# A change to a kernel

A Trainium2 kernel in raw Bass. Each change is traced through the code before it is run; then its result is given, and at the end why.

## The inputs

From the reference program:

~~~python
D_MODEL = 2048
BATCH = 1
SEQ = 256
DEPTH = 2
N_A = DEPTH // 2
N_B = DEPTH - N_A
A_QK_DIM = 128
A_V_DIM = 2 * A_QK_DIM
A_HEADS = D_MODEL // A_V_DIM
A_WIDTH = A_HEADS * A_V_DIM
B_HEAD_DIM = 128
B_HEADS = D_MODEL // B_HEAD_DIM
B_WIDTH = B_HEADS * B_HEAD_DIM
BLOCK = 128
NEG = -1e30
EPS = 1e-5
DN_ALPHA = (2.0 * DEPTH) ** 0.25
DN_BETA = (8.0 * DEPTH) ** -0.25
DEPTH_2 = 1
GRID_W = 64
CTX_LEN = 256
N_MIXERS = 2
S5_GROUP = 16
S5_GROUPS = D_MODEL // S5_GROUP
S5_STATE = 64
S5_DT_MIN = 0.001
S5_DT_MAX = 0.1
HG_HEADS = 16
HG_DK = D_MODEL // HG_HEADS
HG_DV = D_MODEL // HG_HEADS
HG_CHUNK = 32
MLP_HIDDEN = 4 * D_MODEL
NORM_EPS = 1e-6
_drawn_inputs = setup_inputs
def setup_inputs(seed=0):
    out = dict(first_inputs(seed))
    for name, value in second_inputs(seed + 1).items():
        if name != "x":
            out[name + "_2"] = value
    return out
def setup_inputs(seed=0):
    import zlib
    import numpy as np
    out = dict(_drawn_inputs(seed))
    spreads = {}
    factors = {'b_mod': 5.731,
     'a_lam_q1': 7.892,
     'a_lam_k1': 8.0,
     'a_lam_q2': 8.0,
     'a_lam_k2': 6.597,
     'a_subln_g': 25.873,
     'kv_b_mod': 8.0,
     'ctx_2': 83.456,
     'c_ctx_2': 158.848,
     'norm_mix_pre_2': 3.799,
     'norm_mix_post_2': 4.011,
     'norm_mlp_pre_2': 3.584,
     'norm_mlp_post_2': 4.133,
     's5_a_re_2': 200.0,
     's5_a_im_2': 3.732,
     's5_log_dt_2': 4.764,
     's5_b_re_2': 4.348,
     's5_b_im_2': 4.294,
     's5_c_re_2': 4.315,
     's5_c_im_2': 4.269}
    for name, (base, spread) in spreads.items():
        noise = np.random.default_rng([zlib.crc32(name.encode()), seed]).standard_normal(out[name].shape)
        drawn = base * np.exp(spread * noise) if base else spread * noise
        out[name] = __import__('jax').numpy.asarray(drawn.astype(out[name].dtype))
    for name, factor in factors.items():
        out[name] = (out[name] * factor).astype(out[name].dtype)
    return out
~~~

## The kernel

This version passes the check below. Parts that the changes do not touch are left out, as marked.

~~~python
import math
from contextlib import ExitStack
import concourse.bass as bass
from concourse import mybir
F32 = mybir.dt.float32
F32R = mybir.dt.float32r
ALU = mybir.AluOpType
ACT = mybir.ActivationFunctionType
AX = mybir.AxisListType.X
MUL, ADD, SUB, MAX, MIN = ALU.mult, ALU.add, ALU.subtract, ALU.max, ALU.min
D = 2048
KT = 16
# ... lines 13 to 19 left out
GA, GD, GC, GM, GV = (0, 1, 2), (0, 1, 2, 3), (5, 6), (4,), (0, 1, 2, 3, 5, 6)
GL, GT, GO = (0, 1), (2, 3), (2, 3, 5, 6)
class Turns:
    def __init__(self):
        self.at, self.turn, self.had = {}, {}, {}
    def use(self, key, group, dmas=1):
        k = self.turn.get(group, 0)
        self.turn[group] = k + 1
        place = group[k % len(group)]
        self.had[place] = self.had.get(place, 0) + dmas
        self.at[key] = (place, self.had[place])
class Order:
    def __init__(self, sems):
        self.sems, self.n, self.own = sems, {}, None
    def up(self, name):
        self.n[name] = self.n.get(name, 0) + 1
        self.own = (self.sems[name], self.n[name])
        return self.sems[name], 1
# ... lines 38 to 56 left out
N_PRE, NT, NG = 12, 5, 4
# ... lines 58 to 61 left out
FRONT = [(kind, 0, p) for kind in ("wout0", "q", "g", "k", "v", "wout1") for p in range(4)]
GLU = [(kind, 0, p) for p in range(4) for kind in ("value", "gate")]
MLP = [(kind, g, p) for g in range(4) for kind in ("in", "out") for p in range(4)]
STEPS = FRONT + GLU + MLP
N_Q, N_K, N_W1, N_GLU, N_MLP, NS = 4, 12, 20, len(FRONT), len(FRONT) + len(GLU), len(STEPS)
# ... lines 67 to 82 left out
OPERAND = {"pre": 0, N_Q: 1, N_K: 2, N_GLU: 3, N_MLP: 4}
# ... lines 84 to 88 left out
def tables():
    ring, bank = Turns(), Turns()
# ... lines 91 to 117 left out
    for i in range(3):
        bank.use(("cols", i), GA)
    for j in range(8):
        mod(j)
        if j == 4:
            bank.use(("lam",), GA)
# ... lines 124 to 153 left out
    for t in range(21):
        if 0 <= t - 5 < 16:
            bank.use(("ao", t - 5), GC)
        if 0 <= t - 4 < 16:
            bank.use(("at", t - 4), GT)
# ... lines 159 to 164 left out
    for layer in range(2):
        for k in range(8) if layer == 0 else (7,):
            bank.use(("oT", layer, k), (GO, GA)[layer])
        for n in (range(0, N_W1), range(N_W1, N_GLU))[layer]:
            if n in (N_Q, N_K):
                for k in range(8):
                    bank.use(("xt", STEPS[n][0], k), GA)
            if n == N_K:
                bank.use(("zf",), GC)
            step(n)
# ... lines 175 to 184 stand in the diff
            if 0 <= t - 2 < 32:
                bank.use(("ft", t - 2), GT)
            if t < 32:
                bank.use(("fs", t), GL)
            if t in MOD_AT_B:
                mod(MOD_AT_B[t])
            if t in GATE_AT:
                bank.use(("bc", "m1g", GATE_AT[t]), GC)
            if t in TURN_AT_B:
                bank.use(("oT", 1, TURN_AT_B[t]), GT)
# ... lines 195 to 208 left out
    for n in range(N_GLU, NS):
# ... lines 210 to 213 left out
        if n == N_MLP - 1:
            for k in range(8):
                bank.use(("xt", "mlp", k), GA)
    return ring, bank
def build(nc, A, out):
    ctx = ExitStack()
    with ctx:
        ring_t, bank_t = tables()
        names = ["rows", "x", "ctx", "hc", "kk", "lam", "sub", "b", "c", "ar", "ai", "dt", "ms0", "ms1", "cl0", "cl1", "toep", "out", "bcg", "bcb",
                 "zf", "x_out", "x_back", "te0", "te1", "te2", "te3", "st0", "st1", "st2", "p0", "p1", "p2", "p3", "x1",
# ... lines 224 to 230 stand in the diff
        LANDED = [ctx.enter_context(nc.semaphore(f"ring{i}_landed")) for i in range(NSLOT)]
        FILLED = [ctx.enter_context(nc.semaphore(f"bank{i}_filled")) for i in range(7)]
        EMPTIED = [ctx.enter_context(nc.semaphore(f"bank{i}_emptied")) for i in range(7)]
        def landed(*key):
            i, n = ring_t.at[key]
            return LANDED[i], 16 * n
        def filled(*key):
            i, n = bank_t.at[key]
            return FILLED[i], n
        def emptied(*key):
            i, n = bank_t.at[key]
            return EMPTIED[i], n
        def fill(*key):
            return FILLED[bank_t.at[key][0]], 1
        def bank(*key):
            return banks[bank_t.at[key][0]]
        sb = lambda name, n: ctx.enter_context(nc.sbuf_tensor(name, [128, n], F32))
        sbr = lambda name, n: ctx.enter_context(nc.sbuf_tensor(name, [128, n], F32R))
        plain = ExitStack()
# ... lines 250 to 256 stand in the diff
        MODC = sb("MODC", 416)
        st = sb("st", 256)
        cpad = sb("cpad", 512)
        ROWS = sb("mod_rows", 512)
        first = ctx.enter_context(ExitStack())
        sb1 = lambda name, n: first.enter_context(nc.sbuf_tensor(name, [128, n], F32))
        AR = sb1("arena", 28672)
        LT = sb1("LT", 2 * 128 * 17)
        L1, L2 = LT[:, 0:2304], LT[:, 2304:4352]
        MSB = sb1("MSB", 2048)
# ... lines 267 to 271 left out
        first.close()
        second = ExitStack()
        second.enter_context(nc.sbuf_tensor("x_turn", [128, 4096], F32))
        AH, AL, AW = (second.enter_context(nc.sbuf_tensor(n_, [128, 4096], F32R)) for n_ in ("att_hi", "att_lo", "att_w_hi"))
        second.close()
        sb("x_stays", 4096)
        y_mlp = sb("y_mlp", 4096)
        N1 = sb("n1", 4096)
        HH, HL, DH, DL = (sbr(n_, 4096) for n_ in ("in_hi", "in_lo", "hid_hi", "hid_lo"))
        WHI = sbr("w_hi", 4096)
        banks = [ctx.enter_context(nc.psum_tensor(f"bank{i}", [128, 512], F32)) for i in range(8)]
# ... lines 283 to 295 left out
        def slot(*key):
            i = ring_t.at[key][0]
# ... lines 298 to 300 left out
        def chunk_lo(*key):
            i = ring_t.at[key][0]
# ... lines 303 to 338 left out
        ctmp = sm[:, 15 * 128 + 48:15 * 128 + 96]
# ... lines 340 to 344 left out
        def mod_acc(j):
            i = DVE_NO[j] % 2
            return MSB[:, 512 * i:512 * i + 512] if j > 47 else (L2[:, 0:512], L1[:, 1536:2048])[i]
        def mod_base(j):
            return MOD_OFF[MOD_OF[MODS[j][0]]] + MODS[j][1]
        def mod_c(j):
            group = MODS[j][0]
            return slice(1, 3) if group == "m2a" else slice(1, 2) if MOD_OF[group] == "m2" else slice(0, 1)
# ... lines 353 to 356 left out
        smt = [sm[:, i * 128:(i + 1) * 128] for i in range(15)]
# ... lines 358 to 361 left out
        L2v = L2[:, :].rearrange("p (r d t) -> p r d t", r=2, t=8)
# ... lines 363 to 374 left out
        GXB = [sm[:, 0:512], reg(R3 + 2560, 512)]
        def stage(pnl):
            i, before = pnl % 3, pnl // 3
            return sm[:, 512 + 512 * i:1024 + 512 * i], f"st{i}", before
        def proj_dst(pnl):
            which, loc = pnl // 8, pnl % 8
            if which < 2:
                return proj_d[which][:, 512 * loc:512 * loc + 512]
            return proj_d[which].rearrange("p (t n) -> p t n", t=2)[:, loc % 2, 512 * (loc // 2):512 * (loc // 2) + 512]
        distm = L1[:, 0:512].rearrange("p (t s) -> p t s", t=2)
        negm = L1[:, 512:1024].rearrange("p (t s) -> p t s", t=2)
        tri = L1[:, 1024:1536].rearrange("p (t s) -> p t s", t=2)
# ... lines 387 to 395 left out
        t_1, t_2 = sm[:, 512:768], sm[:, 768:1024]
# ... lines 397 to 408 left out
        ss_lat, ss_rows = st[:, 48:50], sm[:, 1152:1168].rearrange("p (t q) -> p t q", t=2)
        to_chunk = sm[:, 1168:1424].rearrange("p (s a t c) -> p s a t c", s=2, a=4, t=2)
        of_row = sm[:, 1696:1704]
# ... lines 412 to 418 left out
        lnG0 = [L2[:, 512 * i:512 * i + 512] for i in range(3)] + [L1[:, 1536:2048]]
        q_shift = st[:, 176:192]
        res_tmp = sm[:, 0:512]
        exb = [MSB[:, 0:512], MSB[:, 1024:1536]]
        wk = [L2[:, 512 * i:512 * i + 512] for i in range(3)] + [L1[:, 1536:2048]]
        wk2 = L2[:, 0:1024].rearrange("p (i x) -> p i x", i=4)
        aT_ = MSB[:, 256:1792].rearrange("p (i x) -> p i x", i=6)
        stat, stat2 = st[:, 128:176], st[:, 128:144]
        ssq_a = st[:, 176:192]
        bs = st[:, 208:256].rearrange("p (t c s) -> p t c s", t=2, c=4)
        def a_p(i):
            return wk[i % 4].rearrange("p (c s) -> p c s", c=2)[:, :, 0:128 * (i % 2 + 1)]
        def a_stat(i):
            return stat[:, 8 * (i % 6):8 * (i % 6) + 8]
        def a_av(i):
            return aT_[:, i % 3 * 2:i % 3 * 2 + 2, :].rearrange("p a b -> p (a b)")
        zw = sm[:, 1792:2048].rearrange("p (k n) -> p k n", k=16)
        bf = sm[:, 1024:1040]
# ... lines 437 to 443 stand in the diff
        Y = reg(12288, 4096).rearrange("p (k q g h) -> p k q g h", k=4, q=8, g=8)
        zT = kmaj(4096)
        def toep_at(i):
            return i // 4 + i % 4 // 2 * 2
        def toep_rows(e):
            return reg(16384 + 2048 * e, 2048)
        def gelu_at(q):
            return reg(4096 + 1024 * q, 1024), reg((12288 if q < 2 else 8192) + 1024 * q, 1024)
        def halved(y, f):
            return y.rearrange("p (r v d) -> p v r d", r=2, v=2)[:, :, :, 32 * f:32 * f + 32]
# ... lines 454 to 468 left out
        PW, PG = HL[:, 1152:1152 + 512 * NT], WHI[:, 0:512 * NG]
        yN = y_mlp[:, :].rearrange("p (t n) -> p t n", t=2)
        aN = N1[:, :].rearrange("p (t n) -> p t n", t=2)
        SQ = sm[:, 0:1024]
        exs = [sm[:, 1024 + 512 * j_:1536 + 512 * j_] for j_ in range(2)]
        ones = st[:, 126:127]
        ssq_g, ssq_x = st[:, 128:136], st[:, 8:12]
        diag = [sm[:, 1024 + 128 * t2:1152 + 128 * t2] for t2 in range(2)]
# ... lines 477 to 479 left out
        row_halves = [(t2, slice(1024 * hf, 1024 * hf + 1024)) for t2 in range(2) for hf in range(2)]
# ... lines 481 to 484 left out
        def whi(h):
            at = AW if h < 8 * N_GLU else DL if h < 8 * N_GLU + 4 else WHI
            return at[:, 1024 * (h % 4):1024 * (h % 4) + 1024].rearrange("p (k n) -> p k n", k=2)
# ... lines 488 to 493 left out
        def tile_hi(i):
            at, n = (PW, NT) if i < 16 * N_PRE else (PG, NG)
            return at[:, 512 * (i % n):512 * (i % n) + 512]
# ... lines 497 to 506 left out
        part_of = [key for key in ring_t.at if key[0] == "mod" and key[-1] < 3 and key[1] not in DVE_MOD]
# ... lines 508 to 521 left out
        def sync_program(sp):
            order = list(ring_t.at)
            held = {}
            def place(*key):
                i = ring_t.at[key][0]
# ... lines 527 to 588 left out
            def step(n):
# ... lines 590 to 592 left out
                elif kind == "out":
# ... lines 594 to 596 left out
            for n in range(N_W1):
# ... lines 598 to 606 left out
            for n in range(N_W1, N_GLU):
# ... lines 608 to 626 left out
            for t2 in range(2):
                sp.wait_ge(S["ln"], 3 + t2)
# ... lines 629 to 664 left out
        def gpsimd_program(g):
# ... lines 666 to 676 left out
            g.memset(ident[:, :], 0.0).then_inc(*o.up("pool"))
            g.wait_ge(*o.own)
            g.affine_select(out=ident[:, :], in_=ident[:, :], compare_op=ALU.not_equal, fill=1.0, base=0,
                            pattern=[[-1, 128]], channel_multiplier=1).then_inc(*o.up("ident"))
# ... lines 681 to 683 left out
            g.dma_start(SUBG[:, :], A["a_subln_g"].to_broadcast([128, 256])).then_inc(S["sub"], 16)
# ... lines 685 to 695 left out
            for i, n in enumerate(("a_lam_q1", "a_lam_k1", "a_lam_q2", "a_lam_k2")):
                g.dma_start(lamv[:, 128 * i:128 * i + 128], A[n].to_broadcast([128, 128])).then_inc(S["lam"], 16)
# ... lines 698 to 726 left out
            def masks():
                g.wait_ge(*filled("proj", 15, 1))
                for t2 in range(2):
# ... lines 730 to 738 left out
                    g.memset(tri[:, t2, :], 1.0).then_inc(*o.up("pool"))
# ... lines 740 to 751 left out
            def norm_rows(l):
                g.dma_start(lnB, A["ln_b"][l:l + 1, :].to_broadcast([128, 2048])).then_inc(S["bcb"], 16)
                g.wait_ge(*filled("oT", l, 7))
                if l == 0:
                    g.dma_start(xv, A["x"][0].rearrange("(t p) n -> p t n", p=128)).then_inc(S["x1"], 16)
                    g.dma_start(L2[:, 0:1536], A["ln_g"][0:1, 0:1536].to_broadcast([128, 1536])).then_inc(S["bcg"], 16)
                    g.dma_start(lnG0[3], A["ln_g"][0:1, 1536:2048].to_broadcast([128, 512])).then_inc(S["bcg"], 16)
                else:
                    g.dma_start(lnG, A["ln_g"][1:2, :].to_broadcast([128, 2048])).then_inc(S["bcg"], 16)
            g.wait_ge(S["on"], 8)
            g.dma_start(zw, A["kv_w"][:, 4096:4112].rearrange("(k p) n -> p k n", p=128)).then_inc(S["zf"], 16)
            g.dma_start(bf, A["kv_b_f"].rearrange("(a n) -> a n", a=1).to_broadcast([128, 16])).then_inc(S["zf"], 16)
            norm_rows(0)
            g.wait_ge(S["ln"], 2)
# ... lines 766 to 774 left out
        def scalar_program(a):
# ... lines 776 to 778 left out
            def copy(dst, src, *to):
                return a.copy(dst, src).then_inc(*(to or o.up("act")))
            def empty(*key):
                o.own = emptied(*key)
                return o.own[0], 1
            def own():
                a.wait_ge(*o.own)
# ... lines 786 to 790 left out
            def turned_in(which, dst, acol_, bcol_, n_scol):
                for k2 in range(1, 8, 2):
                    a.wait_ge(*filled("xt", which, k2))
# ... lines 794 to 800 left out
            def bcast(which, dst, *part):
                for q in part or range(4):
                    a.wait_ge(*filled("bc", which, q))
                    copy(dst[:, 512 * q:512 * q + 512], bank("bc", which, q)[:, :], *empty("bc", which, q))
            def to_T(layer, *part):
                for k2 in part or range(8):
                    a.wait_ge(*filled("oT", layer, k2))
                    if layer == 0:
                        a.wait_ge(S["on"], min(2 * k2 + 2, 8))
# ... lines 810 to 904 left out
            def split_in(which, raw_, acol_, bcol_, n_scol, dst, first=8 * NS):
                for k2 in turned_in(which, raw_, acol_, bcol_, n_scol):
                    if k2 > 1:
                        a.wait_ge(*emptied("xt", which, k2 - 3))
# ... lines 909 to 911 left out
                a.wait_ge(*emptied("xt", which, 6))
# ... lines 913 to 931 left out
            def project(pnl):
                which = pnl // 8
# ... lines 934 to 1017 left out
            for t in range(21):
# ... lines 1019 to 1027 left out
                if 0 <= t - 1 < 16:
                    i = t - 1
                    p, s_ = a_p(i), a_stat(i)
                    a.wait_ge(S["amax"], i + 1)
# ... lines 1032 to 1042 left out
            for n in range(N_W1):
# ... lines 1044 to 1048 left out
                elif n == N_K:
                    a.preload_act_table_set(logs)
                    a.wait_ge(*filled("step", N_K - 1, 1))
                    split_in("k", h_raw["k"], sc1, M("kv", 0), 3, AHk)
                    a.wait_ge(S["zt"], 1)
# ... lines 1054 to 1061 left out
            for t in range(35):
                if 0 <= t - 2 < 32:
                    i = t - 2
                    w_ = 128 * (i % 2 + 1)
# ... lines 1066 to 1069 left out
                if 0 <= t - 1 < 32:
                    i = t - 1
                    p, s_ = wk2[:, i % 4, 0:128 * (i % 2 + 1)], stat2[:, 4 * (i % 4):4 * (i % 4) + 4]
                    a.wait_ge(S["fmax"], i + 1)
# ... lines 1074 to 1086 left out
            for t2 in range(2):
                a.wait_ge(S["ln"], 3 + t2)
# ... lines 1089 to 1173 left out
        def vector_program(v):
            o = Order(S)
            def tt(dst, x, y, op, *to):
                return v.tensor_tensor(dst, x, y, op).then_inc(*(to or o.up("dve")))
            def ts(dst, x, s1, s2, o1, o2, *to):
                if s2 is None:
                    return v.tensor_scalar(dst, x, s1, None, o1).then_inc(*(to or o.up("dve")))
                return v.tensor_scalar(dst, x, s1, s2, o1, o2).then_inc(*(to or o.up("dve")))
            def stt(dst, x, s1, y, o1, o2, *to):
                return v.scalar_tensor_tensor(out=dst, in0=x, scalar=s1, in1=y, op0=o1, op1=o2
                                              ).then_inc(*(to or o.up("dve")))
            def copy(dst, src, *to):
                return v.tensor_copy(dst, src).then_inc(*(to or o.up("dve")))
            def recip(dst, src, *to):
                return v.reciprocal(dst, src).then_inc(*(to or o.up("dve")))
            def empty(*key):
                o.own = emptied(*key)
                return o.own[0], 1
            def own():
                v.wait_ge(*o.own)
# ... lines 1194 to 1202 left out
            def turned_in(which, dst, acol_, bcol_):
                for k2 in range(0, 8, 2):
                    v.wait_ge(*filled("xt", which, k2))
# ... lines 1206 to 1226 left out
            def split_in(which, raw_, acol_, bcol_, hi_, dst, n, first=8 * NS):
                for k2 in turned_in(which, raw_, acol_, bcol_):
                    if k2:
                        v.wait_ge(*emptied("xt", which, k2 - 1))
                        in_lo(dst, hi_, raw_, k2 // 2 - 1, n)
                        w_lo(first + k2 // 2 - 1)
                v.wait_ge(*emptied("xt", which, 7))
# ... lines 1234 to 1281 left out
            def finish(n):
# ... lines 1283 to 1297 left out
                elif kind == "g":
                    for j, b in enumerate(bs_):
                        v.wait_ge(S["gsil"], 2 * p + j + 1)
# ... lines 1301 to 1525 left out
            v.wait_ge(S["ident"], 1)
            v.tensor_reduce(mask16[:, 0:16], ident[:, :].rearrange("p (b h) -> p h b", b=8), AX, ADD).then_inc(*o.up("dve"))
# ... lines 1528 to 1626 left out
            ts(even, even, 512.0, None, MUL, None, *o.up("sq_even"))
# ... lines 1628 to 1677 left out
            for t in range(21):
                if 0 <= t - 3 < 16:
                    i = t - 3
                    p, s_ = a_p(i), a_stat(i)
                    v.wait_ge(S["aexp"], i + 1)
# ... lines 1683 to 1687 left out
                    stt(p[:, 0, :], p[:, 1, :], s_[:, 7:8], p[:, 0, :], MUL, ADD, *o.up("amix"))
                if 0 <= t - 4 < 16:
                    i = t - 4
                    w_ = 128 * (i % 2 + 1)
                    v.wait_ge(*filled("at", i))
                    if i > 2:
                        v.wait_ge(*filled("ao", i - 3))
                    copy(a_av(i)[:, 0:w_], bank("at", i)[:, 0:w_], *empty("at", i))
                if 0 <= t - 1 < 16:
                    i = t - 1
                    h, t2 = i // 2, i % 2
                    w_ = 128 * (t2 + 1)
                    p, s_ = a_p(i), a_stat(i)
                    bv = bank("as", i)[:, :].rearrange("p (c s) -> p c s", c=2)[:, :, 0:w_]
                    v.wait_ge(*filled("as", i))
                    if i > 3:
                        v.wait_ge(*filled("at", i - 4))
# ... lines 1705 to 1707 left out
                    stt(p, distm[:, t2, 0:w_].unsqueeze(1).to_broadcast([128, 2, w_]), -(2.0 ** (-(h + 1))), bv, MUL, ADD,
                        *empty("as", i))
                    own()
                    v.tensor_reduce(s_[:, 0:2], p, AX, MAX, negate=True).then_inc(*o.up("amax"))
# ... lines 1712 to 1714 left out
            ts(ssq_a, ssq_a, 1.0 / 256, 1e-5, MUL, ADD, *o.up("var"))
# ... lines 1716 to 1719 left out
            for h in range(9):
                for t2 in range(2 if h < 8 else 0):
                    oh = oN[0][:, t2, 256 * h:256 * h + 256]
                    stt(oh, oh, rs[:, 2 * h + t2:2 * h + t2 + 1], gN[0][:, t2, 256 * h:256 * h + 256], MUL, MUL,
                        *o.up("on" if t2 else "dve"))
# ... lines 1725 to 1727 left out
            def layer_norm(l):
# ... lines 1729 to 1733 left out
                ts(st[:, 4:6], mv[:, :, 1], 1e-5, None, ADD, None, *o.up("var"))
                newton(st[:, 6:8], st[:, 4:6], st[:, 8:10], 2 + l)
                if l == 0:
                    own()
                    for t2 in range(2):
                        ts(xv[:, t2, :], xv[:, t2, :], mv[:, t2, 0:1], st[:, 6 + t2:7 + t2], SUB, MUL, *o.up("xhat"))
# ... lines 1740 to 1742 left out
                for t2 in range(2):
                    for op, sc_, row in ((SUB, mv[:, t2, 0:1], lnG), (MUL, st[:, 6 + t2:7 + t2], lnB)):
                        own()
                        for hf in range(2):
                            cs = slice(1024 * hf, 1024 * hf + 1024)
                            stt(xv[:, t2, cs], xv[:, t2, cs], sc_, row[:, cs], op, MUL if op is SUB else ADD,
                                *o.up("ln" if hf and op is MUL else "dve"))
            v.memset(ones, 1.0).then_inc(*o.up("ones"))
            for n in range(N_W1):
                if n == N_Q:
# ... lines 1753 to 1755 left out
                    stt(sc1, M("m1", 16), 1.0, C("lng"), ADD, MUL)
                    stt(q_shift, M("m1", 16), 1.0, C("lnb"), ADD, MUL)
# ... lines 1758 to 1761 left out
                elif n == N_K:
                    v.wait_ge(*emptied("xt", "q", 7))
                    v.wait_ge(*filled("step", N_K - 1, 1))
                    own()
                    ts(sc1, M("kv", 16), 1.0, None, ADD, None, *o.up("scol"))
                    split_in("k", h_raw["k"], sc1, M("kv", 0), AHk, ALk, N_K)
                    v.wait_ge(*filled("zf"))
                    v.wait_ge(S["zf"], 32)
                    tt(zz, bank("zf")[:, 0:32].rearrange("p (t h) -> p t h", t=2), bf.unsqueeze(1).to_broadcast([128, 2, 16]), ADD,
                       *empty("zf"))
                    own()
                    ts(tz, zz, -1.0, None, MUL, None)
                    own()
                    tt(tz, tz, zz, MIN, *o.up("zt"))
                    ts(lf, zz, 0.0, None, MIN, None)
                    v.wait_ge(S["zl"], 1)
                    own()
                    tt(lf, lf, tz, SUB, *o.up("lf"))
                round_of(n, n in (N_Q - 1, N_W1 - 1))
                if n == N_K - 1:
# ... lines 1782 to 1791 stand in the diff
                    h, t2 = i // 2, i % 2
                    s_ = stat2[:, 4 * (i % 4):4 * (i % 4) + 4]
                    cs = slice(128 * h, 128 * h + 128)
                    v.wait_ge(S["fexp"], i + 1)
                    recip(s_[:, 2:3], s_[:, 1:2])
                    v.wait_ge(*filled("fo", i))
                    own()
                    stt(oN[1][:, t2, cs], bank("fo", i)[:, 0:128], s_[:, 2:3], gN[1][:, t2, cs], MUL, MUL, *empty("fo", i))
                if 0 <= t - 1 < 32:
                    i = t - 1
                    h, t2 = i // 2, i % 2
                    w_ = 128 * (t2 + 1)
                    p, s_ = wk2[:, i % 4, 0:w_], stat2[:, 4 * (i % 4):4 * (i % 4) + 4]
# ... lines 1805 to 1808 left out
                    stt(p, bank("fs", i)[:, 0:w_], FN[:, t2, h:h + 1], negm[:, t2, 0:w_], ADD, ADD, *empty("fs", i))
                    own()
                    v.tensor_reduce(s_[:, 0:1], p, AX, MAX, negate=True).then_inc(*o.up("fmax"))
                if t - 1 in TURN_AT_B:
                    to_T(1, TURN_AT_B[t - 1])
                if t > 30:
                    w_lo(8 * N_W1 + t - 31)
            to_T(1, 7)
            v.tensor_reduce(of_row, ident[:, :].rearrange("p (c q) -> p q c", q=8), AX, ADD).then_inc(*o.up("dve"))
            v.memset(sm[:, 1168:1424], 0.0).then_inc(*o.up("dve"))
            own()
            for t2 in range(2):
                for a_ in range(4):
                    v.tensor_reduce(to_chunk[:, t2, a_, t2, :], ident[:, :].rearrange("p (c q) -> p c q", q=8), AX, ADD
                                    ).then_inc(*o.up("dve"))
            for n in range(N_W1, N_GLU):
# ... lines 1825 to 1828 left out
            for t2 in range(2):
                ts(ss_rows[:, t2, :], of_row, ss_lat[:, t2:t2 + 1], None, MUL, None, *o.up("ss_rows"))
# ... lines 1831 to 1849 left out
            def gelu_cube(q):
                z, e_ = gelu_at(q)
                v.wait_ge(S["gq"], q + 1)
                ts(e_, e_, 0.044715, 1.0, MUL, ADD)
# ... lines 1854 to 1886 left out
            def row_factors(dst, row, squared, spread_, r):
# ... lines 1888 to 1891 left out
                ts(st[:, 2:4], st[:, 2:4], 1.0 / D, 1e-6, MUL, ADD, *o.up("var"))
# ... lines 1893 to 1895 left out
            def add_scaled(src, i):
                t2, cs = row_halves[i]
                stt(xv[:, t2, cs], src[:, t2, cs], st[:, t2:t2 + 1], xv[:, t2, cs], MUL, ADD, *o.up("xres"))
            def x_factor(t2):
                newton(st[:, 12 + t2:13 + t2], st[:, 2 + t2:3 + t2], st[:, 4 + t2:5 + t2], 6 + t2)
                own()
                ts(diag[t2], ident[:, :], st[:, 12 + t2:13 + t2], None, MUL, None, *o.up("xn"))
            def x_var(t2):
                v.wait_ge(S["xsq"], 2 * t2 + 2)
                ts(st[:, 2 + t2:3 + t2], ssq_x[:, 2 * t2:2 * t2 + 1], ssq_x[:, 2 * t2 + 1:2 * t2 + 2], 1.0 / D, ADD, MUL)
                own()
                ts(st[:, 2 + t2:3 + t2], st[:, 2 + t2:3 + t2], 1e-6, None, ADD, None, *o.up("var"))
# ... lines 1908 to 1917 left out
            stt(pcol, M("m2", 64), 1.0, C("mpre"), ADD, MUL, *o.up("scol"))
# ... lines 1919 to 1930 left out
        def tensor_program(p):
            def mm(dst, l_, r_, start, stop):
                return p.matmul(dst, l_, r_, start=start, stop=stop, skip_group_check=True)
            def tr(dst, src, k=128):
                return p.transpose(dst, src, ident[0:k, 0:k])
            said = {}
            def room(*key):
                i = bank_t.at[key][0]
                if i in said:
                    p.wait_ge(*emptied(*said[i]))
                said[i] = key
# ... lines 1942 to 1962 left out
            def mod_part(j, q):
# ... lines 1964 to 1969 left out
                t.then_inc(*(fill("mod", j) if q == 3 else (S["taken"], 1)))
            def turn_scaled():
                for k2 in range(8):
# ... lines 1973 to 1981 left out
                    t.then_inc(*fill(*key))
            def turn_in(which, src, part=range(8)):
                for k2 in part:
# ... lines 1985 to 1991 left out
                    t.then_inc(*fill(*key))
            def to_T(layer, *part):
                for k2 in part or range(8):
                    key = ("oT", layer, k2)
                    if layer == 0:
                        p.wait_ge(S["on"], k2 + 1)
# ... lines 1998 to 2003 left out
                    t.then_inc(*fill(*key))
            def bcast(which, colap, *part):
                for q in part or range(4):
# ... lines 2007 to 2011 left out
                    t.then_inc(*fill("bc", which, q))
            def multiply(n):
# ... lines 2014 to 2019 left out
                for r in range(8):
# ... lines 2021 to 2033 left out
                    if kind in TURNED:
                        for cb in range(4):
# ... lines 2036 to 2041 left out
                            if r == 7 and cb % 2:
                                t.then_inc(*fill("step", n, cb // 2))
                    else:
                        for j in range(2):
# ... lines 2046 to 2050 left out
                            if r == 7:
                                t.then_inc(*fill("step", n, j))
# ... lines 2053 to 2056 left out
            def pre_tile(i):
# ... lines 2058 to 2065 left out
                for b in range(2):
# ... lines 2067 to 2076 left out
                    if k == 15:
                        t.then_inc(*fill("proj", pn, b))
                if k < 15:
                    t.then_inc(S["tile"], 1)
            p.wait_ge(S["ident"], 1)
            p.wait_ge(S["rows"], 16 * len(row_copies))
            for i in range(3):
                m = min(128, ncol - 128 * i)
                room("cols", i)
                tr(bank("cols", i)[:, 0:m], reg(128 * i, 128)[0:m, :], k=m).then_inc(*fill("cols", i))
            p.wait_ge(S["cact"], 2)
            for j in range(8):
# ... lines 2089 to 2092 left out
                if j == 4:
                    p.wait_ge(S["lam_cols"], 1)
                    room("lam")
                    for i, s_ in enumerate((cr, ci, lbr, lbi)):
                        t = tr(bank("lam")[:, 128 * i:128 * i + 128], s_)
                    t.then_inc(*fill("lam"))
            sums(MOD_END["m0s"])
            turn_in(0, x0, range(6, 8))
            def state(i):
# ... lines 2102 to 2104 left out
                room("st", w, i % 8)
                for j in range(4):
                    h = 4 * h4 + j
                    for g2 in range(2):
                        src = craw[:, r_, g2, h, :] if i >= 8 else braw[:, r_, g2, :, h]
                        t = mm(bank("st", w, i % 8)[64 * g2:64 * g2 + 64, 128 * j:128 * j + 128], src, ident[:, :], True, True)
                t.then_inc(*fill("st", w, i % 8))
            def corners(ch):
                clrv, cliv = (y.rearrange("p (d x) -> p d x", d=8) for y in cl_bufs[ch % 2])
                ko = 0 if ch < 8 else 16
                room("kk", ch)
# ... lines 2116 to 2118 left out
                for i in range(8):
                    dst = bv[32 * (i % 4):32 * (i % 4) + 32, i // 4, :]
                    mm(dst, bd[:, i, 0, :], clrv[:, i, ko:ko + 128], True, False)
                    t = mm(dst, bd[:, i, 1, :], cliv[:, i, ko:ko + 128], False, True)
                t.then_inc(*fill("kk", ch))
# ... lines 2124 to 2134 left out
            def u_turn(run, pc):
                a_, e = pc // 2, pc % 2
                at = slice(32 * a_, 32 * a_ + 32)
# ... lines 2138 to 2140 left out
                room("u", run, pc)
                for j in range(16):
                    t = p.transpose(bank("u", run, pc)[:, 32 * j:32 * j + 32], HT[run][at, e, j, :, :].rearrange("p q h -> p (q h)"),
                                    ident[at, at])
                t.then_inc(*fill("u", run, pc))
            def u_sums(run):
                room("ss", run)
                if run == 0:
                    p.wait_ge(S["sq"], 1)
                    p.wait_ge(S["sq_even"], 1)
                    mm(bank("ss", 0)[:, 0:8], sel[:, :], ssu, True, True).then_inc(*fill("ss", 0))
                else:
                    p.wait_ge(S["ss_rows"], 2)
                    for t2 in range(2):
                        t = mm(bank("ss", 1)[:, 0:8], to_chunk[:, t2].rearrange("p a t c -> p (a t c)"), ss_rows[:, t2, :],
                               t2 == 0, t2 == 1)
                    t.then_inc(*fill("ss", 1))
            p.wait_ge(S["acol"], 1)
            p.wait_ge(S["fu"], 1)
            room("fu")
            for b in range(8):
                t = mm(bank("fu")[:, 64 * b:64 * b + 64], spread[:, b, :, :].rearrange("p q h -> p (q h)"), u_cols, True, True)
            t.then_inc(*fill("fu"))
# ... lines 2164 to 2170 left out
            def v_chunk(key, mv, Uv, d0):
                n = mv.shape[1]
                bv = bank(*key)[:, 0:64 * n].rearrange("p (d r c) -> p d r c", r=2, c=32)
                room(*key)
                for dd in range(n):
                    gp = (d0 + dd) % 64
                    for r_ in range(2):
                        for g2 in range(2):
                            t = mm(bv[64 * g2:64 * g2 + 64, dd, r_, :], mv[:, dd, r_, 64 * g2:64 * g2 + 64],
                                   Uv[:, gp + 64 * g2, :], True, True)
                t.then_inc(*fill(*key))
            for b in range(33):
                if b < 32:
                    p.wait_ge(S["blm"], b + 1)
                    for r in range(2):
                        room("bl", b, r)
                        for j in range(4):
                            t = tr(bank("bl", b, r)[:, 128 * j:128 * j + 128], bls[b % 2][r][:, 128 * j:128 * j + 128])
                        t.then_inc(*fill("bl", b, r))
# ... lines 2190 to 2200 left out
            for t_ in range(21):
                if 0 <= t_ - 5 < 16:
# ... lines 2203 to 2206 left out
                    p.wait_ge(*emptied("at", i))
                    room("ao", i)
                    for s in range(t2 + 1):
                        t = mm(bank("ao", i)[:, 0:256], a_av(i)[:, 128 * s:128 * s + 128], vN[0][:, s, 256 * h:256 * h + 256],
                               s == 0, s == t2)
                    t.then_inc(*fill("ao", i))
                if 0 <= t_ - 4 < 16:
                    i = t_ - 4
                    p.wait_ge(S["amix"], i + 1)
                    room("at", i)
                    for s in range(i % 2 + 1):
                        t = tr(bank("at", i)[:, 128 * s:128 * s + 128], wk[i % 4][:, 128 * s:128 * s + 128])
                    t.then_inc(*fill("at", i))
                if t_ < 16:
                    h, t2 = t_ // 2, t_ % 2
                    w_ = 128 * (t2 + 1)
                    room("as", t_)
                    for c in range(2):
                        t = mm(bank("as", t_)[:, 256 * c:256 * c + w_], qT[0][:, 2 * h + c, 128 * t2:128 * t2 + 128],
                               kT[0][:, 2 * h + c, 0:w_], True, True)
                    t.then_inc(*fill("as", t_))
# ... lines 2228 to 2231 left out
            for n in range(N_W1):
# ... lines 2233 to 2237 left out
                elif n == N_K:
                    p.wait_ge(S["ln"], 2)
                    turn_in("k", xv)
                    p.wait_ge(S["zf"], 32)
                    p.wait_ge(*emptied("xt", "k", 6))
                    p.wait_ge(*emptied("xt", "k", 7))
                    room("zf")
                    for t2 in range(2):
                        for k in range(KT):
                            t = mm(bank("zf")[:, 16 * t2:16 * t2 + 16], h_raw["k"][:, k, 128 * t2:128 * t2 + 128], zw[:, k, :],
                                   k == 0, k == KT - 1)
                    t.then_inc(*fill("zf"))
                multiply(n)
                if n in SUMS_AT:
# ... lines 2252 to 2267 stand in the diff
                    i = t_ - 3
                    h, t2 = i // 2, i % 2
                    p.wait_ge(*emptied("ft", i))
                    room("fo", i)
                    for s in range(t2 + 1):
                        t = mm(bank("fo", i)[:, 0:128], a_av(i)[:, 128 * s:128 * s + 128], vN[1][:, s, 128 * h:128 * h + 128],
                               s == 0, s == t2)
                    t.then_inc(*fill("fo", i))
                if 0 <= t_ - 2 < 32:
                    i = t_ - 2
                    p.wait_ge(S["fexp"], i + 1)
                    room("ft", i)
                    for s in range(i % 2 + 1):
                        t = tr(bank("ft", i)[:, 128 * s:128 * s + 128], wk2[:, i % 4, 128 * s:128 * s + 128])
                    t.then_inc(*fill("ft", i))
                if t_ < 32:
                    h, t2 = t_ // 2, t_ % 2
                    w_ = 128 * (t2 + 1)
                    b = bank("fs", t_)
                    if t_ == 0:
# ... lines 2288 to 2294 stand in the diff
                if t_ in GATE_AT:
                    bcast("m1g", M("m1", 32), GATE_AT[t_])
                if t_ in TURN_AT_B:
                    k2 = TURN_AT_B[t_]
                    p.wait_ge(*emptied("fo", 4 * k2 + 3))
                    to_T(1, k2)
            p.wait_ge(*emptied("fo", 31))
            to_T(1, 7)
            for n in range(N_W1, N_GLU):
                multiply(n)
# ... lines 2305 to 2315 left out
            for f in range(2):
                p.wait_ge(S["step"], 31 * (f + 1))
                for i in range(4):
# ... lines 2319 to 2328 left out
                    room("y", f, i)
                    for j in range(4):
                        out_ = [b[32 * n:32 * n + 32, 128 * j:128 * j + 128] for n in range(4)]
                        for d_ in range(2):
                            for r_ in range(2):
                                for n, (i2, g2) in enumerate(four):
                                    h2 = slice(64 * g2, 64 * g2 + 64)
                                    s_ = Hs[h2, f, 32 * d_:32 * d_ + 32, r_, 4 * i2 + j]
                                    mm(out_[n], s_, cl[i2][h2, d_, j, r_, :], d_ == 0 and r_ == 0, False)
                        for n, (i2, g2) in enumerate(four):
                            t = mm(out_[n], UL[:, 32 * f + 4 * i2 + j + 64 * g2, :], wt[i2][:, 2 * (4 * g4 + j) + g2, :], False, True)
                    t.then_inc(*fill("y", f, i))
                for i in (2, 3):
                    p.wait_ge(*emptied("y", f, i))
                for k in range(4 * f, 4 * f + 4):
                    room("z", k)
                    for q in range(4):
                        t = tr(bank("z", k)[:, 128 * q:128 * q + 128], Y[:, k // 2, 4 * (k % 2) + q, :, :].rearrange("p g h -> p (g h)"))
                    t.then_inc(*fill("z", k))
# ... lines 2348 to 2362 left out
        block = ctx.enter_context(nc.Block())
# ... lines 2364 to 2397 left out
~~~

## The check

Each version is built for the chip and then run in the instruction-level simulator with its race detector on. The run must end, and the outputs must be finite and agree with the reference within bounds. A version can fail by a data race, a semaphore race, a deadlock, NaN or inf, wrong values, a read of memory that it has not written, or a refusal by the build. The simulator fills memory that was never written with NaN and refuses most reads of bytes that still belong to an earlier tile.

## Change 1, to the kernel above

~~~diff
--- before.py
+++ after.py
@@ -175,10 +175,11 @@
             if n == N_Q - 1:
                 for j in MOD_AT_LN:
                     mod(j)
+            if n == N_W1 - 2:
+                for which in ("nFT", "FN"):
+                    bank.use((which,), GA)
         if layer:
             break
-        for n in ("nFT", "FN"):
-            bank.use((n,), GA)
         for t in range(35):
             if 0 <= t - 3 < 32:
                 bank.use(("fo", t - 3), GC)
@@ -224,7 +225,7 @@
                  "dve", "act", "pool",
                  "ident", "cin", "cexp", "cact", "dtexp", "lam_cols", "scol", "mod_sum", "mod_bias", "Bbar", "taken", "half",
                  "tile", "thi", "tlo", "gsig", "bd", "clm", "mask", "lamx", "lame", "acol", "sq", "sq_even", "var", "rs0", "rstd", "u_made", "fu", "ss_rows", "turn_v", "turn_a", "blm",
-                 "amax", "aexp", "amix", "on", "res", "ln", "gsil", "zt", "zl", "lf", "fmax", "fexp", "step",
+                 "amax", "aexp", "amix", "on", "res", "ln", "gsil", "zt", "zl", "lf", "lf3", "fmax", "fexp", "step",
                  "gq", "gx", "gs", "gz", "oth", "hhi", "hlo", "whi", "wlo", "gated", "gsq", "relu2", "hidhi", "hid",
                  "pcol", "xn", "xres", "xsq", "ysq", "xhat", "ones", "dtaken", "dmod"]
         S = {n: ctx.enter_context(nc.semaphore(n)) for n in names}
@@ -250,7 +251,10 @@
         ring = plain.enter_context(nc.sbuf_tensor("ring", [128, NSLOT * SLOTF], F32))
         plain.close()
         ring_r = sbr("ring_lo", NSLOT * SLOTF)
-        sm = sb("sm", 16 * 128)
+        plain = ExitStack()
+        sm = plain.enter_context(nc.sbuf_tensor("sm", [128, 16 * 128], F32))
+        plain.close()
+        sm_r = sbr("sm_r", 16 * 128)
         ident = sb("ident", 128)
         sel = sb("sel", 128)
         cols = sb("cols", 512)
@@ -437,7 +441,8 @@
         lf = sm[:, 1056:1088].rearrange("p (t h) -> p t h", t=2)
         tz = sm[:, 1088:1120].rearrange("p (t h) -> p t h", t=2)
         zz = sm[:, 1120:1152].rearrange("p (t h) -> p t h", t=2)
-        nFT = sm[:, 1408:1664]
+        lf3, one3 = sm[:, 512:704].rearrange("p (t n) -> p t n", t=2), sm_r[0:96, 960:976]
+        nFT, nFT_lo, nFT_rest = sm_r[0:96, 1408:1664], sm_r[0:96, 704:960], L2[0:96, 512:768]
         FN = sm[:, 1664:1696].rearrange("p (t h) -> p t h", t=2)
         VL = reg(20480, 8192).rearrange("p (f k r d) -> p f k r d", f=2, k=32, r=2)
         Hs = reg(4096, 8192).rearrange("p (f k r d) -> p f k r d", f=2, k=64, r=2)
@@ -1782,10 +1787,28 @@
                     mod_bias("kv")
                 elif n == N_K + 4:
                     mod_bias("m1g")
-            v.wait_ge(*filled("nFT"))
-            ts(nFT[0:16, :], bank("nFT")[0:16, 0:256], -1.0, None, MUL, None, *empty("nFT"))
-            v.wait_ge(*filled("FN"))
-            copy(FN, bank("FN")[:, 0:32].rearrange("p (t h) -> p t h", t=2), *empty("FN"))
+                elif n == N_K + 5:
+                    v.memset(lf3, 0.0).then_inc(*o.up("dve"))
+                    v.memset(sm[0:96, 960:976], 0.0).then_inc(*o.up("dve"))
+                    own()
+                    for g3 in range(3):
+                        copy(lf3[:, :, 32 * g3:32 * g3 + 16], lf)
+                        at = slice(32 * g3, 32 * g3 + 16)
+                        copy(one3[at, :], ident[at, at], *o.up("lf3" if g3 == 2 else "dve"))
+                elif n == N_W1 - 2:
+                    v.wait_ge(*filled("nFT"))
+                    ts(nFT, bank("nFT")[0:96, 0:256], -1.0, None, MUL, None)
+                    own()
+                    stt(nFT_rest, bank("nFT")[0:96, 0:256], -1.0, nFT, MUL, SUB, *empty("nFT"))
+                    own()
+                    copy(nFT_lo, nFT_rest)
+                    own()
+                    tt(nFT_rest, nFT_rest, nFT_lo, SUB)
+                    own()
+                    copy(nFT[32:64, :], nFT_lo[32:64, :])
+                    copy(nFT[64:96, :], nFT_rest[64:96, :])
+                    v.wait_ge(*filled("FN"))
+                    copy(FN, bank("FN")[:, 0:32].rearrange("p (t h) -> p t h", t=2), *empty("FN"))
             for t in range(35):
                 if 0 <= t - 3 < 32:
                     i = t - 3
@@ -2252,16 +2275,17 @@
                     sums(SUMS_AT[n])
                 if n in MOD_AT_STEP:
                     mod(MOD_AT_STEP[n])
-            room("nFT")
-            p.wait_ge(S["lf"], 1)
-            for s in range(2):
-                t = mm(bank("nFT")[0:16, 0:256], lf[:, s, :], tri[:, s, :], s == 0, s == 1)
-            t.then_inc(*fill("nFT"))
-            room("FN")
-            for t2 in range(2):
-                for s in range(t2 + 1):
-                    t = mm(bank("FN")[:, 16 * t2:16 * t2 + 16], tri[:, s, 128 * t2:128 * t2 + 128], lf[:, s, :], s == 0, s == t2)
-            t.then_inc(*fill("FN"))
+                if n == N_W1 - 2:
+                    room("nFT")
+                    p.wait_ge(S["lf3"], 1)
+                    for s in range(2):
+                        t = mm(bank("nFT")[0:96, 0:256], lf3[:, s, :], tri[:, s, :], s == 0, s == 1)
+                    t.then_inc(*fill("nFT"))
+                    room("FN")
+                    for t2 in range(2):
+                        for s in range(t2 + 1):
+                            t = mm(bank("FN")[:, 16 * t2:16 * t2 + 16], tri[:, s, 128 * t2:128 * t2 + 128], lf[:, s, :], s == 0, s == t2)
+                    t.then_inc(*fill("FN"))
             p.wait_ge(*emptied("FN"))
             for t_ in range(35):
                 if 0 <= t_ - 3 < 32:
@@ -2288,7 +2312,7 @@
                         p.wait_ge(*emptied("step", N_W1 - 1, 1))
                     room("fs", t_)
                     mm(b[:, 0:w_], qT[1][:, h, 128 * t2:128 * t2 + 128], kT[1][:, h, 0:w_], True, False)
-                    mm(b[:, 0:w_], ident[0:16, h:h + 1].to_broadcast([16, 128]), nFT[0:16, 0:w_], False, True
+                    mm(b[:, 0:w_], one3[:, h:h + 1].to_broadcast([96, 128]), nFT[:, 0:w_], False, True
                        ).then_inc(*fill("fs", t_))
                 if t_ in MOD_AT_B:
                     mod(MOD_AT_B[t_])
~~~

### Trace

1. The diff, in order.
- tables(): the uses of banks `nFT` and `FN` (group GA = banks 0, 1, 2) move from after the step loop to after step `N_W1 - 2` = 18.
- names: adds semaphore `lf3`.
- Allocation: `sm` is opened and closed, then `sm_r` (F32R, same 2048 columns) is opened in its place.
- Views: `lf3` = sm 512:704 as [128, 2, 96]; `one3` = sm_r rows 0:96, columns 960:976; `nFT` = sm_r 1408:1664; `nFT_lo` = sm_r 704:960; `nFT_rest` = L2 512:768.
- Vector: at n = `N_K + 5` = 17 it builds `lf3` and `one3`. At n = 18 it drains nFT in three parts and then FN.
- Tensor: both prefix-sum groups move to the end of n = 18. The stationary operand is now 96 wide.
- The second matmul of `fs` uses `one3` and 96 rows of `nFT`.

2. Space. `plain.close()` frees 8192 bytes per partition and `sm_r` takes 8192, so `ident` keeps its address. `ring`/`ring_lo` use the same form. Growth is zero and the two names cover the same bytes.

3. Column overlaps. lf3 takes 512 to 703, nFT_lo 704 to 959, one3 960 to 975. `bf` starts at 1024, lf ends at 1088, zz ends at 1152, nFT is 1408 to 1663, and FN starts at 1664. The new ranges are disjoint from these. `stage` and `t_1, t_2` also name 512 and up. `stage` serves the projection panels, before the step loop. The uses of `t_1` are left out. The `g` steps, 8 to 11, end before 17. No printed line touches 512:976 between 17 and the end of the fs loop.

4. L2 512:768. `lnG0[1]` is there; its reads come in the rounds of n = 4 and 5, before 17. `mod_acc` uses L2 0:512 or L1 1536:2048, which miss it. `wk2[:, 2]` is exactly L2 512:768. Its first write is the Vector stt for i = 2, after the last read of `nFT_rest`, on the same engine and after further `own()` waits. That region is clear.

5. Building lf3, by hand. Two memsets increment `dve`, and `own()` waits for the second. Vector is in order, so the first is covered. For g3 = 0, 1, 2 lf goes to columns 0:16, 32:48, 64:80 of each t. ident[at, at], with at = 0:16, 32:48, 64:80, gives a 16x16 identity block in one3 at the same start partitions, which are legal quadrant starts. The last copy raises `lf3` to 1. The tensor engine waits `p.wait_ge(S["lf3"], 1)`, and the earlier copies precede that increment on a strict FIFO engine. The removed wait on `lf` is subsumed, since lf was written at n = 12 and the copies read it afterwards on Vector.

6. Is lf itself settled when copied? `tt(lf, lf, tz, SUB, *o.up("lf"))` is at n = 12. Six rounds and an `own()` on later Vector instructions stand between, and the memset's completion follows it in order.

7. Prefix sums. lf3[:, s, :] [128, 96] times tri[:, s, :] [128, 256], s = 0, 1, gives [96, 256], 1024 bytes of one bank. Start and stop are as before. Rows 16:32, 48:64 and 80:96 are sums of zeros. `tri` is written by GpSimd after proj 15, and its wait is older than these reads by the whole attention. `wk[3]` is L1 1536:2048 and tri is L1 1024:1536, so attention does not overwrite it.

8. The split. nFT = round(-F). rest = -F - nFT, with one PSUM input and one SBUF input, which is legal. nFT_lo = round(rest), then rest = rest - nFT_lo. Rows 32:64 of nFT take lo, and rows 64:96 take the remainder, rounded. An `own()` stands between each dependent pair. Each group of 16 rows held the same F, so rows 0:16, 32:48, 64:80 hold hi, lo, remainder. Summed by the three ones of `one3[:, h:h+1]`, they give -F for head h nearly to fp32. Could wrong values come from the narrower format? The three parts close it.

9. Release of nFT's bank. `empty("nFT")` now hangs on the stt, the last PSUM reader. The later copies touch SBUF only. The tensor engine's first fs is behind `p.wait_ge(*emptied("FN"))`. Vector raises that after all nFT copies, so the moved values are complete before fs.

10. Does the move create a cycle? At the end of n = 18 the tensor engine calls `room("nFT")`, which waits for the last tenant of that GA bank. Vector waits `filled("nFT")` after round_of(18). If the tenant is step 18 and Vector empties it only in round_of(19), both stand still. The flag `n in (N_Q - 1, N_W1 - 1)` hints that some finishing is put off to the next round. The group of step's banks, the body of round_of and the engine that empties a `v` step are left out. The similar place at n = 12 does run: Vector waits `filled("zf")` before round_of(12), with step 11 perhaps unfinished. The cycle is therefore neither shown nor excluded, and this is the weightiest doubt.

11. Order of the turns. Table order is step 18, nFT, FN, step 19. The tensor engine runs multiply(18), sums, mod if `MOD_AT_STEP` holds 18, nFT, FN, multiply(19). The semaphore counts agree, provided the left-out mod lines precede the new `if`; the diff's context is consistent with that.

12. The fs group. The stationary operand is one3[:, h:h+1] broadcast to [96, 128] with step 0. The moving operand is nFT[:, 0:w_], w_ = 128 or 256. Both are F32R, and K = 96 starts at partition 0. start=False adds where the first matmul set the bits over 128 partitions and w_ columns. Both write fp32 to one bank. The Trainium skill does not say that a step-0 stationary operand is refused for F32R.

13. Unwritten bytes in one3. Rows 16:32, 48:64, 80:96 come only from the memset, through the name `sm`. The bytes are zeros, not NaN, and the memset is ordered by `own()`. They are read under the name sm_r. A check of owners by name could object. The printed lines do not show such a check applied to aliased raw tensors. Zero is also exact in F32R.

14. Later use of sm. `v.memset(sm[:, 1168:1424])` overlaps nFT's first columns (1408 to 1423). It comes after the t loop, and Vector has by then waited for the last fs and fo. `SQ` is later still.

15. Weighing. The arithmetic, layout and printed ordering hold. The riskiest new access is the fs read of `nFT`/`one3`, closed by `p.wait_ge(*emptied("FN"))` and `lf3`. The residual risks are a bank cycle at n = 18 (D) first, then the aliased memset. The forecast is a pass, with moderate confidence.

Verdict before the run: it passes the check (chance of passing: 60 in 100).

### Result

The version read memory that it had not written, or went out of bounds.

~~~text
RuntimeError: Attempt to read data for sbuf tensor sm_r (id: 9) accessed memory that's potentially conflicting with
  - sm (line 255, 
~~~

## Trying a fix

Step 13 found it. `sm_r` is the tensor read, and `sm` at line 255 owns bytes; the message is cut there. These are likely `one3`'s padding rows, zeroed through `sm`. The repair must write those zeros under `sm_r`; a copy from cleared `lf3` also converts them to F32R.

~~~diff
--- before.py
+++ after.py
@@ -1790,5 +1790,6 @@
                 elif n == N_K + 5:
                     v.memset(lf3, 0.0).then_inc(*o.up("dve"))
-                    v.memset(sm[0:96, 960:976], 0.0).then_inc(*o.up("dve"))
+                    own()
+                    copy(one3, lf3[0:96, 0, 0:16])
                     own()
                     for g3 in range(3):
~~~

Every row of `one3` is now written under `sm_r`, as `nFT` and `nFT_lo` already are. The new `own()` orders the clear before the copy, and the existing one orders the copy before `lf` and the identity blocks overwrite its source and target. Semaphore counts follow `o.up`, and no space is added. The refused read is likely in `fs`, past the feared stop at step 18. A later `sm` reader in left-out lines or a fault behind this one remains possible. Chance of passing: 82 in 100.

The patched version passed the check.

The run confirms that the refused read is gone and that no later fault shows, the moved groups at step 18 included; the patched version was not run on a chip. The patch only quiets the check: `one3` holds the same zeros and identity blocks as before. It keeps the whole change and gives up one memset for one copy plus one more `own()` on Vector. No printed place needs the same repair.

## Why change 1 failed

The deciding rule comes from the message and the stated check: for most reads, bytes last written under one overlapping tensor may not be read under another. Before the change, the second `fs` matmul read `ident[0:16, h:h+1]` and `nFT[0:16, 0:w_]`, and each operand was written and read under a single name. The message does not name the operand; the patched run does settle it, since only the clearing of `one3` differs and the refusal is gone.

On a chip both names are the same address, zero has the same bits in both types, and `own()` orders the memset before the copies. `lf3` and `emptied("FN")` order them before the matmul. By the code, only the checker objects; not run on a chip.

The trace in hindsight. Step 13 went wrong. It found the right bytes and then dismissed them with "The printed lines do not show such a check applied to aliased raw tensors". The check's own text says that the simulator refuses most reads of bytes that still belong to an earlier tile, and `sm` and `sm_r` are two separately allocated tensors. Splitting the 96 rows by writer name, 48 under each, would have shown the fault before the run.

Step 2 is true about space and addresses: the two names cover the same bytes. It says nothing of the checker's ownership, which is a separate question. Step 15 ranked the aliased memset below the bank cycle and called `lf3` and `emptied("FN")` the closing lines, though they give order only.

The cycle doubted in step 10 does not occur: the patched version has the same moved groups at `N_W1 - 2` and ran to its end.

To carry over. When a buffer gets a second tensor name over the same bytes, split each operand read under the new name by the name that last wrote each row, including padding rows filled by a memset. For most reads, correct bytes and correct order do not satisfy this checker if some rows still belong to the old name.
